# A change to a kernel

A Trainium2 kernel in Tile. Each change is traced through the code before it is run; then its result is given, and at the end why.

## The inputs

From the reference program:

~~~python
D_MODEL = 2048
BATCH = 1
SEQ = 512
DEPTH = 1
CHUNK = 64
N_META = 16
Q_BLOCK = 128
EPS = 1e-6
NEG_BIG = -1e30
MLA_HEADS = 8
Q_LORA = 512
KV_LORA = 512
NOPE_DIM = 128
ROPE_DIM = 64
V_DIM = 128
ROPE_THETA = 10000.0
SB_HEADS = 8
SB_HEAD_DIM = 128
A_WIDTH = MLA_HEADS * V_DIM
B_WIDTH = SB_HEADS * SB_HEAD_DIM
IN_SPLITS = (Q_LORA, KV_LORA, ROPE_DIM, B_WIDTH, B_WIDTH, B_WIDTH, D_MODEL, D_MODEL)
IN_COLS = sum(IN_SPLITS)
PEER_HEADS = 8
PEER_NKEYS = 128
PEER_N_EXPERTS = PEER_NKEYS * PEER_NKEYS
PEER_TOPK = 16
PEER_QDIM = 256
PEER_HALF = PEER_QDIM // 2
PEER_BLOCK = 128
kernel_name = "hybrid_mla_stickbreaking_peer_block"
_drawn_inputs = setup_inputs
def setup_inputs(seed: int = 0) -> dict:
    key = jax.random.key(seed)
    ks = jax.random.split(key, 20)
    f32 = jnp.float32
    def nrm(k, shape, scale):
        return jax.random.normal(k, shape, f32) * scale
    def gain(k, shape):
        return 1.0 + 0.05 * jax.random.normal(k, shape, f32)
    offsets = jax.random.randint(ks[1], (BATCH, 1), 0, 64) * CHUNK
    positions = (offsets + jnp.arange(SEQ, dtype=jnp.int32)[None, :]).astype(jnp.int32)
    return {
        "x": nrm(ks[0], (BATCH, SEQ, D_MODEL), 1.0),
        "positions": positions,
        "meta_tokens": nrm(ks[2], (N_META, D_MODEL), 1.0),
        "norm_mix_g": gain(ks[3], (DEPTH, D_MODEL)),
        "w_in": nrm(ks[4], (DEPTH, D_MODEL, IN_COLS), D_MODEL ** -0.5),
        "mla_q_norm_g": gain(ks[5], (DEPTH, Q_LORA)),
        "mla_w_uq": nrm(ks[6], (DEPTH, Q_LORA, MLA_HEADS * (NOPE_DIM + ROPE_DIM)), Q_LORA ** -0.5),
        "mla_kv_norm_g": gain(ks[7], (DEPTH, KV_LORA)),
        "mla_w_uk": nrm(ks[8], (DEPTH, KV_LORA, MLA_HEADS * NOPE_DIM), KV_LORA ** -0.5),
        "mla_w_uv": nrm(ks[9], (DEPTH, KV_LORA, MLA_HEADS * V_DIM), KV_LORA ** -0.5),
        "w_branch_a": nrm(ks[10], (DEPTH, A_WIDTH, D_MODEL), A_WIDTH ** -0.5),
        "w_branch_b": nrm(ks[11], (DEPTH, B_WIDTH, D_MODEL), B_WIDTH ** -0.5),
        "w_out": nrm(ks[12], (DEPTH, D_MODEL, D_MODEL), D_MODEL ** -0.5),
        "norm_ffn_g": gain(ks[13], (DEPTH, D_MODEL)),
        "peer_w_q": nrm(ks[14], (DEPTH, D_MODEL, PEER_HEADS * PEER_QDIM), D_MODEL ** -0.5),
        "peer_sub_keys": nrm(ks[15], (DEPTH, PEER_HEADS, 2, PEER_NKEYS, PEER_HALF), PEER_HALF ** -0.5),
        "peer_u": nrm(ks[16], (DEPTH, PEER_N_EXPERTS, D_MODEL), D_MODEL ** -0.5),
        "peer_v": nrm(ks[17], (DEPTH, PEER_N_EXPERTS, D_MODEL), 0.2),
        "final_norm_g": gain(ks[18], (D_MODEL,)),
    }
def setup_inputs(seed=0):
    import zlib
    import numpy as np
    out = dict(_drawn_inputs(seed))
    spreads = {}
    factors = {'mla_q_norm_g': 8.0, 'mla_kv_norm_g': 7.213, 'norm_ffn_g': 8.0}
    for name, (base, spread) in spreads.items():
        noise = np.random.default_rng([zlib.crc32(name.encode()), seed]).standard_normal(out[name].shape)
        drawn = base * np.exp(spread * noise) if base else spread * noise
        out[name] = __import__('jax').numpy.asarray(drawn.astype(out[name].dtype))
    for name, factor in factors.items():
        out[name] = (out[name] * factor).astype(out[name].dtype)
    return out
~~~

## The kernel

This version passes the check below. Parts that the changes do not touch are left out, as marked.

~~~python
import math
from contextlib import ExitStack
import numpy as np
import concourse.bass as bass
import concourse.tile as tile
from concourse import mybir
F32 = mybir.dt.float32
F32R = mybir.dt.float32r
BF16 = mybir.dt.bfloat16
F16 = mybir.dt.float16
I32 = mybir.dt.int32
U32 = mybir.dt.uint32
# ... lines 13 to 15 left out
PSUM = bass.MemoryType.PSUM
DRAM = bass.MemoryType.DRAM
NOSYNC = mybir.DependencyInfo(mybir.DependencyClass.NoSync, mybir.DependencyReason.DATA)
SYNC = mybir.DependencyInfo(mybir.DependencyClass.Sync, mybir.DependencyReason.DATA)
P = 128
D = 2048
KC = D // P
SEQ = 512
META = 16
LEN = SEQ + META
XW = 576
EPS = 1e-6
NEG = -1e30
H = 8
QL = 512
ROPE = 64
NK = 128
# ... lines 33 to 47 stand in the diff
STAY = (6, 7)
STEPS = [[(g, q) for q in ((0, 1, 2) if i % 2 == 0 else (3, 4, 5)) for g in (i - 1, i) if 0 <= g < NG] +
         [(i, q) for q in STAY if i < NG] for i in range(NG + 1)]
BLOCKS = [b for step in STEPS for b in step]
assert len(set(BLOCKS)) == len(BLOCKS) == 8 * NG
IN_SPLITS = (512, 512, 64, 1024, 1024, 1024, D, D)
OFFS = np.cumsum((0,) + IN_SPLITS)
CONST = {}
MIXER_CONST = ("perm", "freq", "sign", "halfpi")
EARLY_CONST = ("tri", "neg")
def _constants():
    p = np.arange(P)
    cols = {
# ... lines 61 to 67 left out
        "iota": np.arange(TOPK)[None, :] * np.ones((P, 1)),
        "first": np.where(np.arange(TOPK) < 4, 16 * np.arange(TOPK), 48 + 4 * np.arange(TOPK))[None, :] * np.ones((P, 1)),
# ... lines 70 to 74 left out
    for part in range(3):
        arrs, o = [], 0
        for k, v in cols.items():
            if part == (1 if k in MIXER_CONST else 2 if k in EARLY_CONST else 0):
                v = np.asarray(v, np.float64).astype(np.float32)
                CONST[k] = (part, o, o + v.shape[1])
                o += v.shape[1]
                arrs.append(v)
        out.append(np.ascontiguousarray(np.concatenate(arrs, axis=1)))
# ... lines 84 to 89 left out
SELECT = np.concatenate([np.arange(P)[:, None] * n // P == np.arange(n)[None, :] for n in NS[1:]], axis=1).astype(np.float32)
# ... lines 91 to 114 left out
def _layout(x, positions, meta_tokens, norm_mix_g, w_in, mla_q_norm_g, mla_w_uq, mla_kv_norm_g,
# ... lines 116 to 120 left out
    sub, u, v = f(peer_sub_keys)[0], f(peer_u)[0], f(peer_v)[0]
# ... lines 122 to 124 left out
    def half(w, hf):
# ... lines 126 to 163 left out
    ut = u.reshape(NK, NK, 2, 8, P).transpose(0, 2, 4, 3, 1).reshape(NK * 2, P, 1024)
    vb = v.reshape(NG, GRP, P, 8, 256).transpose(0, 3, 2, 1, 4).reshape(NG, 8, P, 1024)
    vb = np.stack([vb[b] for b in BLOCKS])
    xt = np.concatenate([f(meta_tokens), f(x)[0]], axis=0).T.reshape(KC, P, LEN)
    pos = np.concatenate([np.arange(META, dtype=np.int32), f(positions)[0].astype(np.int32)])
    gains = np.concatenate([f(g).reshape(-1, P).T for g in
                            (norm_mix_g, mla_q_norm_g, mla_kv_norm_g, norm_ffn_g, final_norm_g)], axis=1)
    c = np.ascontiguousarray
    return {"front": front, "ut": c(ut), "vb": c(vb), "u": c(u), "v": c(v), "xt": c(xt),
            "pos": c(pos[None]), "gains": c(gains), "mla_mask": MLA_MASK, "select": SELECT, "const": CONST_ARR[0], "const_m": CONST_ARR[1], "const_e": CONST_ARR[2],
            "iota": c(np.broadcast_to(np.arange(P, dtype=np.float32), (P, P)))}
def _two_pi_pieces(scale):
    out, rest = [], 2.0 * math.pi * scale
    for _ in range(4):
# ... lines 178 to 188 left out
def body(tc, nc, a, dbg=None):
    V, S, T, G, SP = nc.vector, nc.scalar, nc.tensor, nc.gpsimd, nc.sync
    top = ExitStack()
    cp = top.enter_context(tc.tile_pool(name="const", bufs=1, side="left"))
    wp = top.enter_context(tc.tile_pool(name="weights", bufs=3, side="left"))
    pp = top.enter_context(tc.tile_pool(name="psum", bufs=8, space=PSUM))
    dp = top.enter_context(tc.tile_pool(name="dram", bufs=1, space=DRAM))
    def ps_tile(name="ps"):
        return pp.tile([P, 512], F32, name=name, tag="ps")
    more = {"n": 0, "pool": None, "tails": None}
    def raw_half():
        return wp.tile([P, 1024], F32, name="wr", tag="wr", bufs=4)
    def wtile(src, eng=None, parts=False):
        more["n"] += 1
        raw = raw_half()
        if more["tails"] is not None and more["n"] % 5 in (1, 3):
            hi, lo = more["tails"][more["n"] % 5 // 2]
        else:
            w_ = more["pool"] if more["pool"] is not None and more["n"] % 4 == 0 else wp
            hi = w_.tile([P, 1024], F32R, name="wh", tag="wh")
            lo = w_.tile([P, 1024], F32R, name="wl", tag="wl")
        def load(s):
# ... lines 211 to 217 stand in the diff
        return hi, lo
    def front(name, m=0, hf=0, eng=None, parts=False):
        return wtile(a["front"][FIDX[(name, m, hf)]], eng, parts)
    def mm3(ps, wh, wl, xh, xl, start, stop):
        T.matmul(ps, wl, xh, start=start, stop=False)
        T.matmul(ps, wh, xl, start=False, stop=False)
        T.matmul(ps, wh, xh, start=False, stop=stop)
    def split(hi, lo, src, eng=None):
        S.activation(hi, src, AF.Copy)
        (eng or V).tensor_sub(lo, src, hi.bitcast(F32))
    def dump(name, ap):
        if dbg is not None and name in dbg:
            SP.dma_start(dbg[name], ap)
    def ln_exp(after=None):
        ins = S.preload_act_table_set("natural_log_exp_and_others")
        if after is not None:
            tc.add_manual_dep(ins.ins, after.ins.name, NOSYNC, reason="after the last function of another set")
# ... lines 235 to 243 left out
    gates = dp.tile([2, KC, P, SEQ], F32, name="gates")
    ht_d = dp.tile([KC, P, SEQ], F32, name="ht_d")
    gwb_d = dp.tile([NB, P], F32, name="gwb_d")
    eob_d = dp.tile([NB, P], I32, name="eob_d")
    xn_d = dp.tile([NB, D], F32, name="xn_d")
    h_d = dp.tile([NG, P, GRP, ND], F32, name="h_d")
    g_d = dp.tile([NG, P, NBT, GRP, TH], F32, name="g_d")
    def rstd(out, ssq, n, dim, pool, tags=("rs_v", "rs_r", "rs_t"), bufs=None):
        w = n // (2 if n > 512 else 1)
        for c0 in range(0, n, w):
            ps = ps_tile()
            T.matmul(ps[:, :w], ones, ssq[:, c0:c0 + w], start=True, stop=True)
            if tags is None:
# ... lines 257 to 262 left out
            S.activation(t, ps[:, :w], AF.Ln, scale=1.0 / dim, bias=C("eps"))
            V.tensor_scalar(v, ps[:, :w], 1.0 / dim, EPS, ALU.mult, ALU.add)
            S.activation(r0, t, AF.Exp, scale=-0.5)
# ... lines 266 to 280 left out
    lw = low.enter_context(tc.tile_pool(name="low", bufs=1, side="left", reuse_waits="tile"))
# ... lines 282 to 291 left out
    QC = [(META, SEQ)]
# ... lines 293 to 305 left out
    with tc.tile_pool(name="load", bufs=3, side="right") as lp:
        nil = lp.tile([P, SEQ], BF16, name="nil", bufs=1)
        G.memset(nil, 0.0)
        ps = ps_tile()
        for _ in range(9):
# ... lines 311 to 333 left out
        third = proj("cq", 2, QC)
        for c, raw in enumerate(raws):
            sq = S.activation(ssx if c == 0 else raw, raw, AF.Square)
            tc.add_manual_dep(sq.ins, more["xh"].ins.name, NOSYNC, reason="after the parts")
            if c:
                add = V.tensor_add(ssx, ssx, raw)
                tc.add_manual_dep(add.ins, more["xl"].ins.name, NOSYNC, reason="after the parts")
# ... lines 341 to 344 left out
    ap_ = stage.enter_context(tc.tile_pool(name="sba", bufs=1, side="right"))
# ... lines 346 to 350 left out
    def evac(dst, pss, cols):
        for ps, (c0, n) in zip(pss, cols):
            o = c0 - cols[0][0]
            ins = V.tensor_mul(dst[:, o:o + n], ps[:, :n], rx[:, c0:c0 + n])
# ... lines 355 to 407 left out
        for t0, n in ((0, 4), (4, 1)):
# ... lines 409 to 434 left out
        S.activation(ex, ex, AF.Ln, bias=ones[:, :1])
# ... lines 436 to 470 left out
        ps = ps_tile()
# ... lines 472 to 480 left out
    def gate(n):
        for _ in range(n):
            m, gi = gate_todo.pop(0)
            gt = ap_.tile([P, SEQ], F32, name="gt")
            ev = evac(gt, proj(("ga", "gb")[gi], m, QC), QC)
# ... lines 486 to 511 left out
        ln_exp(S.activation(cos_t, k0, AF.Sin, scale=-1.0, bias=C("halfpi")))
# ... lines 513 to 542 left out
    yp = yap.enter_context(tc.tile_pool(name="ya", bufs=1, side="right", reuse_waits="tile"))
# ... lines 544 to 547 left out
    lp = stage.enter_context(tc.tile_pool(name="mla", bufs=1, side="right", reuse_waits="tile"))
# ... lines 549 to 554 left out
    for hi, lo, raw in ((cqh, cql, cqs), (ckh, ckl, ckvs)):
# ... lines 556 to 573 left out
    lq = stage.enter_context(tc.tile_pool(name="rotary", bufs=1, side="left", reuse_waits="tile"))
# ... lines 575 to 632 left out
        (ps,) = lora(qk["w"][0], hj, cqh, cql, [(0, SEQ)])
        split(qnh, qnl, ps)
        yield
        for ps, (c0, n) in zip(lora(qk["w"][1], hj, ckh, ckl, KCOLS), KCOLS):
# ... lines 637 to 639 left out
    def mla_s(h):
# ... lines 641 to 644 left out
        for i in range(4):
# ... lines 646 to 664 left out
            for pi, (c0, n) in enumerate(parts):
                S.activation(pt[:, o + c0:o + c0 + n], pss[pi][:, :n], AF.Exp, bias=nb, scale=at_scale,
                             accum_out=sm[:, pi:pi + 1])
# ... lines 668 to 677 left out
        py = ps_tile()
# ... lines 679 to 712 left out
    for h in range(H):
# ... lines 714 to 719 left out
        run(*([mla_s(h + 1)] if h + 1 < H else []), *([mla_p(h + 2)] if h + 2 < H else []), mla_y(h))
    stage.close()
    hgs = ExitStack()
    stage = ExitStack()
    sp2 = stage.enter_context(tc.tile_pool(name="branch", bufs=1, side="right"))
    ys = [(yah, yal)]
    for n, y in (("b", yb),):
        yh_ = sp2.tile([P, H, SEQ], F32R, name=f"yh_{n}")
        yl_ = sp2.tile([P, H, SEQ], F32R, name=f"yl_{n}")
        for h in range(H):
            split(yh_[:, h], yl_[:, h], y[:, h])
        ys.append((yh_, yl_))
    mixer.close()
    merge = ExitStack()
    bp = merge.enter_context(tc.tile_pool(name="merge", bufs=1, side="left"))
    mgh = bp.tile([P, KC, SEQ], F32R, name="mgh")
    mgl = bp.tile([P, KC, SEQ], F32R, name="mgl")
    for m in range(KC):
        acc = []
        for name, yh_, yl_, gi in (("wa", *ys[0], 0), ("wb", *ys[1], 1)):
            gt = sp2.tile([P, SEQ], F32, name="g2", bufs=4)
            SP.dma_start(gt, gates[gi, m])
            wh, wl = front(name, m)
            ps = ps_tile()
            for k in range(8):
                s = slice(k * P, (k + 1) * P)
                mm3(ps, wh[:, s], wl[:, s], yh_[:, k], yl_[:, k], k == 0, k == 7)
            sg = S.activation(gt, gt, AF.Sigmoid)
            V.tensor_mul(gt, gt, ps)
            acc.append(gt)
        G.tensor_add(acc[0], acc[0], acc[1])
        split(mgh[:, m], mgl[:, m], acc[0])
    ln_exp(sg)
    stage.close()
    yap.close()
    xp_ = top.enter_context(tc.tile_pool(name="natural", bufs=1, side="right"))
    xg = xp_.tile([P, D], F32, name="xg")
    xgb = xp_.tile([P, D], F32, name="xgb")
    hgp = hgs.enter_context(tc.tile_pool(name="hg", bufs=1, side="right"))
    hgh = hgp.tile([P, KC, SEQ], F32R, name="hgh")
    hgl = hgp.tile([P, KC, SEQ], F32R, name="hgl")
# ... lines 761 to 767 stand in the diff
            pt_ = ps_tile()
            for j, (x_, w) in enumerate(((xg, P), (xgb, NB))):
                T.transpose(pt_[:w, j * P:(j + 1) * P], gr[:, j, :w], ident)
                S.activation(x_[:w, m * P:(m + 1) * P], pt_[:w, j * P:(j + 1) * P], AF.Copy)
        for m in range(KC):
            xr = op.tile([P, SEQ], F32, name="xr", bufs=3)
            SP.dma_start(xr, a["xt"][m][:, META:])
            ps = ps_tile()
            for hf in range(2):
                wh, wl = front("wo", m, hf)
                for k in range(8):
                    s = slice(k * P, (k + 1) * P)
                    kk = hf * 8 + k
                    mm3(ps, wh[:, s], wl[:, s], mgh[:, kk], mgl[:, kk], kk == 0, kk == KC - 1)
            V.tensor_add(xr, xr, ps)
            S.dma_start(ht_d[m], xr)
            gm = gain("ffn")[:, m:m + 1]
            if m == KC - 1:
                sq = op.tile([P, SEQ], F32, name="hsq")
                S.activation(sq, xr, AF.Square)
                V.tensor_add(rh_, rh_, sq)
            S.activation(hgh[:, m], xr, AF.Copy, scale=gm)
            V.scalar_tensor_tensor(hgl[:, m], xr, gm, hgh[:, m].bitcast(F32), ALU.mult, ALU.subtract)
            if m < KC - 1:
                sq = rh_ if m == 0 else op.tile([P, SEQ], F32, name="hsq")
                G.tensor_mul(sq, xr, xr)
                if m:
                    G.tensor_add(rh_, rh_, sq)
            gr = op.tile([P, 2, P], F32, name="gr") if m < KC - 1 else gr_last
            V.tensor_scalar(gr[:, 0], xr[:, TA:], gm, None, ALU.mult)
            V.tensor_scalar(gr[:, 1, :NB], xr[:, ND:TA], gm, None, ALU.mult)
            late.append((m, gr))
            if m:
                natural(*late.pop(0))
    last_natural = late.pop(0)
    merge.close()
    if dbg is not None and "h1" in dbg:
        SP.dma_start(dbg["h1"], ht_d)
    rt = ExitStack()
    rp = rt.enter_context(tc.tile_pool(name="routes", bufs=1, side="left"))
    act = rp.tile([P, P], F32, name="act")
    gw_all = rp.tile([P, 4, P], F32, name="gw_all")
    eo = rp.tile([P, P], I32, name="eo")
    actb = rp.tile([P, NB], F32, name="actb")
    gwb = rp.tile([P, NB], F32, name="gwb")
    eob = rp.tile([P, NB], I32, name="eob")
    stage = ExitStack()
    rk = stage.enter_context(tc.tile_pool(name="rank", bufs=1, side="right"))
    lists = rk.tile([P, D], F32, name="lists")
    v1, i1 = (lists[:, c * D // 2:(c + 1) * D // 2].rearrange("p (t h k) -> p t h k", t=4, h=16) for c in range(2))
    i1 = i1.bitcast(U32)
    def top16(vals, idx, src, n):
        wk = rk.tile([P, NK], F32, name="wk")[:, :n]
        V.max(vals[:, :8], src)
        V.max_index(idx[:, :8], vals[:, :8], src)
        V.match_replace(wk, vals[:, :8], src, -3.0e38)
        V.max(vals[:, 8:], wk)
        V.max_index(idx[:, 8:], vals[:, 8:], wk)
    iota = C("iota")
    sh2 = [P, H, TOPK]
# ... lines 828 to 836 stand in the diff
        shp = [P, 2, TOPK, TOPK]
        tv = pool.tile([P, H, TOPK], F32, name="tv", bufs=1)
        ef = keys[ti] = pool.tile([P, 2, H, TOPK], F32, name="ef", bufs=1)
        for h0 in range(0, H, n):
            hs = slice(2 * h0, 2 * (h0 + n))
            vv, ii = (t[:, ti, hs].rearrange("p (h c) k -> p h c k", c=2) for t in (v1, i1))
            i1f = pool.tile([P, 4, 2, TOPK], F32, name="i1f", bufs=1)[:, :n]
            V.tensor_copy(i1f, ii)
            cand = pool.tile([P, 512], F32, name="cand", bufs=1)[:, :n * 112].rearrange("p (h x) -> p h x", x=112)
            for x0, a0, na, nb in ((0, 0, 4, 16), (64, 4, 12, 4)):
                V.tensor_tensor(cand[:, :, x0:x0 + na * nb].rearrange("p h (a b) -> p h a b", b=nb),
                                vv[:, :, 0, a0:a0 + na, None].to_broadcast([P, n, na, nb]),
                                vv[:, :, 1, None, :nb].to_broadcast([P, n, na, nb]), ALU.add)
            step = pool.tile([P, 4, TOPK], F32, name="step", bufs=1)[:, :n]
            V.tensor_copy(step[:, :, :1], i1f[:, :, 0, :1])
            V.tensor_sub(step[:, :, 1:], i1f[:, :, 0, 1:], i1f[:, :, 0, :TOPK - 1])
            yield
            tp = pool.tile([P, 4, TOPK], U32, name="tp", bufs=1)[:, :n]
            for h in range(n):
                top16(tv[:, h0 + h], tp[:, h], cand[:, h], 112)
                yield
            pf, pb = (pool.tile([P, 4, TOPK], F32, name=x, bufs=1)[:, :n] for x in ("pf", "pb"))
            tmp = pool.tile([P, 512], F32, name="tmp", tag="cand", bufs=1)[:, :2 * n * TOPK]
            tmp = tmp.rearrange("p (c h k) -> p c h k", c=2, k=TOPK)
# ... lines 861 to 866 left out
            V.scalar_tensor_tensor(p12, pf, 64.0, p12, ALU.is_ge, ALU.mult)
            V.tensor_sub(pb, pb, p12)
            yield
            for c, (place, table, op_) in enumerate(((pf, C("first"), ALU.is_ge), (pb, iota, ALU.is_equal))):
                for h in range(0, n, 2):
                    oh = pool.tile([P, 512], F32, name="oh", tag="cand", bufs=1).rearrange("p (h k a) -> p h k a", h=2, k=TOPK)
                    key = step[:, h:h + 2] if c == 0 else i1f[:, h:h + 2, 1]
                    V.tensor_tensor(oh, place[:, h:h + 2, :, None].to_broadcast(shp), table[:, None, None, :].to_broadcast(shp), op_)
                    yield
                    V.tensor_tensor(oh, oh, key[:, :, None, :].to_broadcast(shp), ALU.mult)
# ... lines 877 to 887 stand in the diff
        sm = pool.tile([P, H], F32, name="gsum", bufs=1)
        V.reduce_sum(sm, gw, axis=AX.X)
# ... lines 890 to 900 stand in the diff
            wh, wl = wtile(a["ut"][2 * e + hf])
            for kc in range(8):
                s = slice(kc * P, (kc + 1) * P)
                kk = hf * 8 + kc
# ... lines 905 to 912 stand in the diff
            G.dma_start(t, ht_d[len(raws)][:, :ND])
            raws.append(t)
        sk = {}
        def scores(hc, qh, ql):
            ps = ps_tile()
            skh, skl = sk["now"]
            s = slice(hc % 8 * P, (hc % 8 + 1) * P)
            for ti in range(4):
                t = slice(ti * P, (ti + 1) * P)
                mm3(ps[:, t], qh[:, t], ql[:, t], skh[:, s], skl[:, s], True, True)
            sc = sp_.tile([P, 4, NK], F32, name="sc")
            S.activation(sc, ps.rearrange("p (t n) -> p t n", n=NK), AF.Copy)
            for ti in (3, 2, 0, 1):
                top16(v1[:, ti, hc], i1[:, ti, hc], sc[:, ti], NK)
            if hc % 4 == 3:
                for _ in range(10):
                    next(early, None)
        late = []
        wq = {(0, hf): front("wq", 0, hf, G if hf else V) for hf in range(2)}
        for _ in range(KC):
            raw_in()
        for hc in range(16):
            ps = ps_tile()
            for hf in range(2):
                wh, wl = wq.pop((hc, hf)) if (hc, hf) in wq else front("wq", hc, hf, G if hf else V)
                for k in range(8):
                    s = slice(k * P, (k + 1) * P)
                    kk = hf * 8 + k
                    mm3(ps, wh[:, s], wl[:, s], hgh[:, kk], hgl[:, kk], kk == 0, kk == KC - 1)
                    if (hc, kk) == (0, 3):
                        rstd(rh_, rh_, SEQ, D, sp_, ("qf", "sc", "sc"))
            qh = sp_.tile([P, SEQ], F32R, name="pqh")
            ql = sp_.tile([P, SEQ], F32R, name="pql")
            qf = sp_.tile([P, SEQ], F32, name="qf")
            if hc == 0:
                for hf in range(2):
                    wq[1, hf] = front("wq", 1, hf)
                for m in range(KC):
                    V.scalar_tensor_tensor(raws[m], raws[m], gain("ffn")[:, m:m + 1], rh_[:, :ND], ALU.mult, ALU.mult)
# ... lines 952 to 957 stand in the diff
                S.dma_start(xn_d, xgb[:NB])
            split(qh, ql, qf)
            late.append((hc, qh, ql))
            if hc == 1:
                V.memset(rh_[:, :ND], 1.0)
            if hc == 4:
# ... lines 964 to 979 stand in the diff
                skl = sp_.tile([P, 1024], F32R, name="skl", bufs=1)
# ... lines 981 to 992 stand in the diff
    SP.dma_start(iota_f, a["iota"])
    iota_b = gr_last[:, 0].bitcast(F16).rearrange("p (k t) -> p k t", t=2)
    S.activation(iota_b, iota_f[:, :, None].to_broadcast([P, P, 2]), AF.Copy)
    keys_b = gr_last[:, 1].bitcast(F16).rearrange("p (c t) -> p c t", c=2)
    more_oh = up.tile([P, 2, 2, P, 2], F16, name="more_oh", bufs=1)
    ohs = [x[:, i] for x in (rh_.bitcast(F16).rearrange("p (i c k t) -> p i c k t", i=2, c=2, t=2), more_oh) for i in range(2)]
    wos = up.tile([P, 4, 2, P, 2], F16, name="wos", bufs=1)
    piece = more_oh.rearrange("p i c k t -> p (i c k t)")[:, :P]
    wt_low = up.tile([P, P], F32, name="wt_low", bufs=1)
    def after_gelu(ins):
        if "gelu" in more:
            tc.add_manual_dep(ins.ins, more["gelu"].ins.name, NOSYNC, reason="not before its block")
    def gates_of(ti):
        ef = keys[ti]
        ps = ps_tile()
        for j, src in enumerate((ef[:, 0].rearrange("p h k -> p (h k)"), ef[:, 1].rearrange("p h k -> p (h k)"),
                                 gw_all[:, ti])):
            T.transpose(ps[:, j * P:(j + 1) * P], src, ident)
        S.activation(keys_b, ps[:, :2 * P].rearrange("p (c t) -> p c t", c=2), AF.Copy)
        w, rest = ps[:, 2 * P:3 * P], ps[:, 3 * P:]
        V.tensor_scalar(piece, w, GW, None, ALU.mult)
        wt = gw_all[:, ti], wt_low
        V.tensor_copy(wt[0], piece)
        V.scalar_tensor_tensor(rest, w, GW, wt[0], ALU.mult, ALU.subtract)
# ... lines 1017 to 1019 left out
        n = min(P, ND - ti * P)
        m = n // 2
        for p in range(m + 5):
            q0 = p - 4
            if q0 >= 0 and q0 % 2 == 0 and q0 < m:
                bank = ps_tile()
                for q in range(q0, min(q0 + 2, m)):
                    for t in range(2):
                        o = ((q - q0) * 2 + t) * P
                        for c in (1, 0):
                            T.matmul(bank[:, o:o + P], ohs[q % 4][:, 1, :, t], wos[:, q % 4, c, :, t],
                                     start=c == 1, stop=c == 0)
                banks.append((bank, ti * P + 2 * q0, min(4, n - 2 * q0)))
            if p < m:
                V.tensor_tensor(ohs[p % 4], keys_b[:, :, None, 2 * p:2 * p + 2].to_broadcast([P, 2, P, 2]),
                                iota_b[:, None].to_broadcast([P, 2, P, 2]), ALU.is_equal)
            yield
            gate_out()
            if p < m:
                for t in range(2):
                    for c in range(2):
# ... lines 1041 to 1047 stand in the diff
                return
            ps, tok, w = banks.pop(0)
            b, o = tok // TB, tok % TB
            if o == 0:
                gb["now"] = [vi.tile([P, TB // TH, NK // 2, TH], F32, name="gb", tag="gin") for _ in range(2)]
            for hf, half in enumerate(gb["now"]):
# ... lines 1054 to 1060 stand in the diff
    def routing():
        for ti in (2, 0, 1):
            yield from route(ti, 4, rk)
            routed.append(ti)
            while routed:
                yield
    def gating():
        for _ in range(NT):
            while not routed:
                yield
            g_ = gates_of(routed[0])
            next(g_)
            routed.pop()
            yield
            yield from g_
        while banks:
            gate_out(1)
            yield
        gs["gated"] = True
# ... lines 1080 to 1142 stand in the diff
    held = {}
    def group_in(g):
        if g not in held:
            ht = hin_tile()
            SP.dma_start(ht, h_d[g])
            held[g] = [ht, group_g(g)]
# ... lines 1149 to 1156 stand in the diff
            row_step(more["lo"], 7 if gs["six"] is not None and gs["six"] + 5 <= n < OWN - 7 else 5 if n < OWN - 5 else 3)
    more["tails"] = [(Tail(hgh, k), Tail(hgl, k)) for k in (0, 8)]
    for e in range(NK):
        g = e // GRP
        if e == NK // 2:
            spread_rows()
        if e == NK - 4:
            assert next(steps, steps) is steps and next(gate_steps, steps) is steps
            assert gs["done"] >= OWN
            group_in(0)
        def beside(hf):
            next(gate_steps, None)
            if hf == 0:
# ... lines 1170 to 1177 stand in the diff
                beside(hf)
        else:
            ps = u_products(e, beside)
        hb = up.tile([P, ND], F32, name="hb")
        more["gelu"] = S.activation(hb, ps[:, :ND], AF.Gelu)
        S.dma_start(h_d[g][:, e % GRP], hb)
        if e == NK - 2:
            gated(*held[0])
            parts = {0: [vi.tile([P, D], F32R, name=x, tag=t)[:, :GRP * ND].rearrange("p (j t) -> p j t", t=ND)
                         for x, t in (("vah", "gin"), ("val", "hin"))]}
            split(*parts[0], held.pop(0)[0])
        if e == NK - 1:
            group_in(1)
        rows_due(e + 0.5)
    assert gs["done"] == NU
    more["tails"] = None
    stage.close()
    hgs.close()
    fin = ExitStack()
    ap2 = fin.enter_context(tc.tile_pool(name="acc", bufs=1, side="right", reuse_waits="tile"))
    vp = fin.enter_context(tc.tile_pool(name="vp", bufs=2, side="left", reuse_waits="tile"))
    more["pool"] = fin.enter_context(tc.tile_pool(name="weights_v", bufs=1, side="left", reuse_waits="tile"))
# ... lines 1200 to 1205 stand in the diff
        for c0 in range(0, KC, 8):
            ps = ps_tile()
            for c in range(8):
                T.matmul(ps[:, c * n:(c + 1) * n], y(c0 + c), sel, start=True, stop=True)
            V.tensor_add(acc[:, c0:c0 + 8, cols], acc[:, c0:c0 + 8, cols],
                         ps[:, :8 * n].rearrange("p (c t) -> p c t", t=n))
    def group_split(g):
        parts[g] = [vp.tile([P, GRP, ND], F32R, name=x, bufs=3) for x in ("vah", "val")]
        split(*parts[g], held.pop(g)[0])
    n = 0
    gs["pool"] = vp
    ssf = ap2.tile([P, SEQ], F32, name="ssf")
    rf = ap2.tile([P, SEQ], F32, name="rf")
    def fin_add(c, t0, t1, first):
        t = slice(t0, t1)
        sq = ssf if first else vp.tile([P, SEQ], F32, name="fsq", bufs=1)
        S.activation(sq[:, t], acc[:, c, t], AF.Square)
        if not first:
            V.tensor_add(ssf[:, t], ssf[:, t], sq[:, t])
    def fin_out(t0, t1):
        sc = vp.tile([P, D], F32, name="sc", tag="row", bufs=1).rearrange("p (k t) -> p k t", t=SEQ)
        rstd(rf[:, t0:t1], ssf[:, t0:t1], t1 - t0, D, [sc[:, k] for k in range(3)], None)
        for c0, n in ((0, 1), (1, 2), (3, 3), (6, 3), (9, 3), (12, 2), (14, 1), (15, 1)):
            for c in range(c0, c0 + n):
                V.scalar_tensor_tensor(acc[:, c, t0:t1], acc[:, c, t0:t1], gain("fin")[:, c:c + 1],
                                       rf[:, t0:t1], ALU.mult, ALU.mult)
            SP.dma_start(a["out"][c0:c0 + n, :, t0:t1].rearrange("k p t -> p k t"), acc[:, c0:c0 + n, t0:t1])
    banks_of, begun, done = {}, {STAY[0] * 2 + c for c in range(4)}, []
    def residual(c, dst, t):
        ld = S.dma_start(dst, ht_d[c][:, t])
        tc.add_manual_dep(ld.ins, more["last"].ins.name, NOSYNC, reason="keeps the loads spread")
    at = 0
    for i, step in enumerate(STEPS):
        if i == NG - 1:
            assert gs["done"] == len(todo)
            ln_exp(more["last"])
            gather_sums(lambda c: xgb[:, c * P:(c + 1) * P], BC[1], select[:, :NS[1]])
            for c in range(0, KC, 4):
                ps = ps_tile()
                for j in range(4):
                    T.transpose(ps[:, j * P:(j + 1) * P], xg[:, (c + j) * P:(c + j + 1) * P], ident)
                V.tensor_add(acc[:, c:c + 4, TA:], acc[:, c:c + 4, TA:], ps.rearrange("p (j t) -> p j t", t=P))
                for j in range(4):
                    fin_add(c + j, ND, SEQ, c + j == 0)
        for qi, (g, q8) in enumerate(step):
            wh, wl = wtile(a["vb"][at])
            at += 1
            if i + 1 < NG and qi == QM:
                gated(*held[i + 1])
            if qi == 0 and 3 <= i < 15:
                hres = vp.tile([P, ND], F32, name="hres", bufs=1)
                residual(i - 3, hres, slice(0, ND))
# ... lines 1258 to 1266 stand in the diff
            if qi == 6 and 3 <= i < 15:
                follows(V.tensor_add(acc[:, i - 3, :ND], acc[:, i - 3, :ND], hres), "not before its load is due")
            if i + 1 < NG and qi == (QS if i else 4):
                group_split(i + 1)
                if i + 2 < NG:
                    group_in(i + 2)
            for dc in range(2):
                c = q8 * 2 + dc
                goes_on = c in banks_of
                stays = g < NG - 1 and (q8 in STAY or (g + 1, q8) in step)
                ps = banks_of.pop(c) if goes_on else ps_tile()
                ah, al = parts[g]
                for j in range(GRP):
                    s = slice(j * 256 + dc * P, j * 256 + (dc + 1) * P)
                    mm3(ps[:, :ND], wh[:, s], wl[:, s], ah[:, j], al[:, j], j == 0 and not goes_on,
                        j == GRP - 1 and not stays)
                if stays:
                    banks_of[c] = ps
                    mark = more["lo"]
                elif c not in begun:
                    begun.add(c)
                    mark = V.tensor_copy(acc[:, c, :ND], ps[:, :ND])
                else:
                    mark = V.tensor_add(acc[:, c, :ND], acc[:, c, :ND], ps[:, :ND])
                n += 1
                while gs["done"] < len(todo) and gs["done"] - NU <= np.interp(n, *PACE_V):
                    row_step(mark, 4)
                if i >= NG - 1 and not stays:
                    fin_add(c, 0, ND, not done)
                    done.append(c)
            if (i, qi) == (NG - 1, 2):
                fin_out(ND, SEQ)
    assert sorted(done) == list(range(KC))
    fin_out(0, ND)
    fin.close()
    rt.close()
    top.close()
def kernel(**inputs):
# ... lines 1305 to 1310 left out
    aps["out"] = nc.dram_tensor("out", (KC, P, SEQ), F32, kind="ExternalOutput").ap()
# ... lines 1312 to 1316 left out
~~~

## The check

Each version is built for the chip and then run in the instruction-level simulator with its race detector on. The run must end, and the outputs must be finite and agree with the reference within bounds. A version can fail by a data race, a semaphore race, a deadlock, NaN or inf, wrong values, a read of memory that it has not written, or a refusal by the build. The simulator fills memory that was never written with NaN and refuses most reads of bytes that still belong to an earlier tile. Tile gives a tile its slot at its first write; tiles of one tag take their slots in the order in which the code first writes them, while other ready work may be reordered; a deadlock over slots is found when the kernel is built. The race detector takes semaphore waits and drains, with what follows from them, as order. Queue order serves between TensorE's matmuls and transposes, except in the row-tile case below; on another engine it does not order a compute instruction's write after an earlier compute instruction's read, whatever the distance. It also counts as data races, when nothing orders them, two engines on one PSUM bank and 32-partition quadrant, reads included; two matmuls from different row tiles of one tiling mode into one bank and quadrant; and two Pool instructions in which different Q7 cores both read or both write the same 16 partitions, the cores being counted from each operand's start partition. A wait on an engine's compute instruction covers its earlier compute instructions. Most reads of SBUF or PSUM bytes last written under another tensor's name are refused, padding included.

## Change 1, to the kernel above

~~~diff
--- before.py
+++ after.py
@@ -33,15 +33,15 @@
 NE = NK * NK
 TOPK = 16
 TA = SEQ - P
-NS = 128, 32, 16
-NB = NS[1] + NS[2]
+NS = 128, 32, 16, 8
+NB = sum(NS[1:])
 ND = TA - NB
-BC = slice(ND, ND + NS[2]), slice(ND + NS[2], TA)
+BO = [sum(NS[i + 1:]) for i in range(len(NS))]
+BC = [slice(ND + BO[i], ND + BO[i] + n) for i, n in enumerate(NS)]
 NT = 3
 GRP = 4
 TB, TH = 32, 16
-NBT = ND // TH
-assert ND % TH == 0
+NBT = -(-ND // TH)
 GW = 32768.0
 QM, QS = 3, 5
 NG = NK // GRP
@@ -211,7 +211,9 @@
             SP.dma_start(raw[:, s], src[:, s])
             r = raw[:, s].rearrange("p (k c) -> p k c", c=P) if isinstance(hi, Tail) else raw[:, s]
             more["last"] = S.activation(hi[:, s], r, AF.Copy)
-            more["lo"] = (eng or V).tensor_sub(lo[:, s], r, hi[:, s].bitcast(F32))
+            sub = (eng or V).tensor_sub(lo[:, s], r, hi[:, s].bitcast(F32))
+            if eng is not G:
+                more["lo"] = sub
         if parts:
             return hi, lo, load
         load(slice(0, 1024))
@@ -761,7 +763,7 @@
     rh_ = hgp.tile([P, SEQ], F32, name="rh_")
     gr_last = hgp.tile([P, 2, P], F32, name="gr_last")
     rcol = hgp.tile([P, 1], F32, name="rcol")
-    rcolb = hgp.tile([P, 2], F32, name="rcolb")
+    rcolb = hgp.tile([P, 4], F32, name="rcolb")
     with tc.tile_pool(name="outp", bufs=2, side="right") as op:
         late = []
         def natural(m, gr):
@@ -828,9 +830,10 @@
     er = rk.tile([P, P], I32, name="er")
     keys = {}
     def spread_rows():
-        for o, t0, n in ((0, NS[2], NS[1]), (NS[1], 0, NS[2])):
+        for (o, _), t0, n in zip(cuts, BO[1:], NS[1:]):
             for to, src in ((eob, eob_d), (gwb, gwb_d)):
                 SP.dma_start(to[:, o:o + n], src[t0:t0 + n].rearrange("t (r k) -> (t r) k", r=P // n))
+    cuts = [(sum(NS[1:i]), sum(NS[1:i + 1])) for i in range(1, len(NS))]
     def copies(dst, t0, n):
         SP.dma_start(dst, xn_d[t0:t0 + n, None, :].to_broadcast([n, P // n, D]))
     def route(ti, n, pool):
@@ -877,11 +880,10 @@
                     yield
                     V.reduce_sum(ef[:, c, h0 + h:h0 + h + 2], oh, axis=AX.X)
                     yield
-        e_ = pool.tile([P, H, TOPK], F32, name="e_", bufs=1)
-        V.scalar_tensor_tensor(e_, ef[:, 0], float(NK), ef[:, 1], ALU.mult, ALU.add)
-        ev = e_.rearrange("p h k -> p (h k)")
-        if ti == 3:
-            V.tensor_copy(eo, ev)
+            if ti == 3:
+                e_ = pool.tile([P, n, TOPK], F32, name="e_", bufs=1)
+                V.scalar_tensor_tensor(e_, ef[:, 0, h0:h0 + n], float(NK), ef[:, 1, h0:h0 + n], ALU.mult, ALU.add)
+                V.tensor_copy(eo[:, h0 * TOPK:(h0 + n) * TOPK], e_.rearrange("p h k -> p (h k)"))
         gw = gw_all[:, ti].rearrange("p (h k) -> p h k", k=TOPK)
         V.tensor_tensor(gw, tv, tv[:, :, :1].to_broadcast(sh2), ALU.subtract)
         S.activation(gw, gw, AF.Exp)
@@ -890,11 +892,75 @@
         V.reciprocal(sm, sm)
         V.tensor_tensor(gw, gw, sm[:, :, None].to_broadcast(sh2), ALU.mult)
         if ti == NT - 1:
-            V.tensor_copy(er, ev)
+            e_ = pool.tile([P, H, TOPK], F32, name="e_", bufs=1)
+            V.scalar_tensor_tensor(e_, ef[:, 0], float(NK), ef[:, 1], ALU.mult, ALU.add)
+            V.tensor_copy(er, e_.rearrange("p h k -> p (h k)"))
             b0 = ND - (NT - 1) * P
             SP.dma_start(eob_d, er[b0:])
             SP.dma_start(gwb_d, gw_all[b0:, NT - 1])
     early = route(3, 2, rk)
+    NR = sum(NS)
+    slots = [[(i, k) for k in range(n)] for i, n in enumerate(NS)]
+    NU = 200
+    todo = [("u", *s) for i in range(3) for s in slots[i]]
+    todo += [("v", *s) for s in slots[0][:NU - NR]] + [("u", *s) for s in slots[3]]
+    todo += [("v", *s) for s in slots[3] + slots[0][NU - NR:NU - NR + 44] + slots[2] + slots[0][NU - NR + 44:] + slots[1]]
+    PACE = (0, 14, 60, 124, NK - 0.5), (11, 26, 94, 194.5, NU)
+    PACE_V = (0, 64, 488), (0, 20, 2 * NR - NU)
+    OWN = NU - 9
+    xs, ys = [xg, xgb, lists, lists], [xg, xgb]
+    acts = [act] + [actb[:, a:b] for a, b in cuts]
+    gws = [gw_all[:, 3]] + [gwb[:, a:b] for a, b in cuts]
+    eos = [eo] + [eob[:, a:b] for a, b in cuts]
+    rcols = [rcol] + [rcolb[:, j:j + 1] for j in range(len(cuts))]
+    gs = {"sent": 0, "done": 0, "pool": None, "gated": False, "six": None, "third": False, "x": 1, "rows": None, "vi": None}
+    rows = {}
+    def send():
+        n = gs["sent"]
+        src, part, k = todo[n]
+        if gs["gated"] and gs["six"] is None:
+            gs["six"] = n
+        if gs["vi"] is None:
+            tag = "rows"
+        elif n < OWN and gs["six"] is not None:
+            tag = ("rows", "hin", "gin", "rows", "hin", "gin", "rows")[(n - gs["six"]) % 7]
+        else:
+            tag = ("rows", "hin")[n % 5 % 2] if n < OWN else "rows"
+        if tag != "rows":
+            row = gs["vi"].tile([P, D], F32, name="row", tag=tag)
+        elif gs["pool"] is not None and n % 4 == 0:
+            row = gs["pool"].tile([P, D], F32, name="row", bufs=1)
+        else:
+            row = gs["rows"].tile([P, D], F32, name="row")
+        G.indirect_dma_start(out=row, out_offset=None, in_=a[src],
+                             in_offset=bass.IndirectOffsetOnAxis(ap=eos[part][:, k:k + 1], axis=0))
+        rows[n] = row
+        gs["sent"] += 1
+    def row_step(mark, lead):
+        n = gs["done"]
+        while gs["sent"] < min(len(todo), n + lead):
+            send()
+        (src, part, k), row = todo[n], rows.pop(n)
+        w = acts[part][:, k:k + 1]
+        if src == "u":
+            assert part < 2 or gs["x"] == part
+            ins = V.scalar_tensor_tensor(row, row, 1.0, xs[part], ALU.mult, ALU.mult, accum_out=w)
+        else:
+            y = ys[min(part, 2)]
+            if part > 1:
+                row = row.rearrange("p (c d) -> p c d", d=P)
+            if k == 0:
+                ins = V.tensor_scalar(y, row, w, None, ALU.mult)
+            else:
+                ins = V.scalar_tensor_tensor(y, row, w, y, ALU.mult, ALU.add)
+        tc.add_manual_dep(ins.ins, mark.ins.name, NOSYNC, reason="keeps the gathers spread")
+        gs["done"] += 1
+        if gs["done"] == sum(NS[:3]) + 8:
+            gs["x"] = 3
+            copies(lists, BO[3], NS[3])
+        if src == "u" and k == NS[part] - 1:
+            S.activation(acts[part], acts[part], AF.Gelu, scale=rcols[part])
+            V.tensor_mul(acts[part], acts[part], gws[part])
     def u_products(e, beside=lambda hf: None):
         ps = ps_tile()
         for hf in range(2):
@@ -905,8 +971,9 @@
                 mm3(ps[:, :ND], wh[:, s], wl[:, s], hgh[:, kk, :ND], hgl[:, kk, :ND], kk == 0, kk == KC - 1)
             beside(hf)
         return ps
-    with tc.tile_pool(name="score", bufs=2, side="left") as sp_, \
-            tc.tile_pool(name="normed", bufs=KC, side="right") as xn:
+    normed = ExitStack()
+    xn = normed.enter_context(tc.tile_pool(name="normed", bufs=KC, side="left"))
+    with tc.tile_pool(name="score", bufs=2, side="right") as sp_:
         raws = []
         def raw_in():
             t = xn.tile([P, ND], F32, name="xn")
@@ -952,6 +1019,8 @@
             if hc == 1:
                 for m in range(KC):
                     split(hgh[:, m, :ND], hgl[:, m, :ND], raws[m])
+                normed.close()
+                gs["rows"] = rt.enter_context(tc.tile_pool(name="rows", bufs=3, side="left"))
             V.tensor_mul(qf, ps, rh_)
             if hc == 0:
                 natural(*last_natural)
@@ -964,16 +1033,16 @@
                 pt_ = ps_tile()
                 rr = sp_.tile([P, 4, NK], F32, name="sc")
                 T.transpose(pt_[:, :P], rh_[:, TA:], ident)
-                for j, (t, n) in enumerate(zip((BC[1], BC[0]), NS[1:])):
+                for j, (t, n) in enumerate(zip(BC[1:], NS[1:])):
                     V.tensor_copy(rr[:, j].rearrange("p (t r) -> p t r", r=P // n), rh_[:, t, None].to_broadcast([P, n, P // n]))
                     T.transpose(pt_[:, (j + 1) * P:(j + 2) * P], rr[:, j], ident)
                 V.tensor_copy(rcol, pt_[:, :1])
-                for j in range(2):
+                for j in range(len(NS) - 1):
                     V.tensor_copy(rcolb[:, j:j + 1], pt_[:, (j + 1) * P:(j + 1) * P + 1])
             if hc:
                 scores(*late.pop(0))
             if hc == 1:
-                copies(xgb, NS[2], NS[1])
+                copies(xgb, BO[1], NS[1])
             if hc % 8 == 0:
                 wr_ = raw_half()
                 skh = sp_.tile([P, 1024], F32R, name="skh", bufs=1)
@@ -981,12 +1050,17 @@
                 SP.dma_start(wr_, a["front"][FIDX[("sub", hc // 8, 0)]])
                 split(skh, skl, wr_)
                 sk["now"] = (skh, skl)
+            if hc == 4:
+                for _ in range(3):
+                    send()
+            if hc > 4:
+                row_step(more["lo"], 3)
         ahead = u_products(0)
         scores(*late.pop(0))
     vi = rt.enter_context(tc.tile_pool(name="vi", bufs=2, side="left"))
+    gs["vi"] = vi
     def hin_tile():
         return vi.tile([P, D], F32, name="hin", tag="hin")[:, :GRP * ND].rearrange("p (j t) -> p j t", t=ND)
-    rw = rt.enter_context(tc.tile_pool(name="rows", bufs=3, side="left"))
     up = stage.enter_context(tc.tile_pool(name="up", bufs=2, side="left"))
     gb = {}
     iota_f = raw_half()[:, :P]
@@ -1041,7 +1115,6 @@
                         after_gelu(S.activation(wos[:, p % 4, c, :, t], ohs[p % 4][:, 0, :, t], AF.Copy,
                                                 scale=wt[c][:, 2 * p + t:2 * p + t + 1]))
     banks = []
-    gs = {"sent": 0, "done": 0, "pool": None, "gated": False, "six": None, "third": False}
     def gate_out(hold=3):
         for _ in range(min(2, len(banks))):
             if banks[0][1] % TB == 0 and len(banks) < hold:
@@ -1054,7 +1127,7 @@
                 after_gelu(S.activation(half[:, o // TH, :, o % TH:o % TH + w],
                                         ps.rearrange("p (t f i) -> p f i t", t=4, f=2)[:, hf, :, :w], AF.Copy,
                                         scale=1.0 / GW))
-                if (o + w) % TH == 0:
+                if (o + w) % TH == 0 or tok + w == ND:
                     G.dma_start(g_d[hf * NG // 2:(hf + 1) * NG // 2, :, tok // TH].rearrange("g p j t -> p g (j t)"),
                                 half[:, o // TH].rearrange("p (g j) t -> p g (j t)", j=GRP))
     routed = []
@@ -1080,63 +1153,8 @@
     for _ in early:
         pass
     steps, gate_steps = routing(), gating()
-    NR = sum(NS)
-    slots = [[(i, k) for k in range(n)] for i, n in enumerate(NS)]
-    todo = [("u", *s) for i in range(3) for s in slots[i]]
-    todo += [("v", *s) for s in slots[0][:8] + slots[2] + slots[0][8:] + slots[1]]
-    NU = NR + 8
-    PACE = (2, 14, 60, 124, NK - 0.5), (0, 10, 76, 178.5, NU)
-    PACE_V = (0, 64, 488), (0, 20, 2 * NR - NU)
-    OWN = 175
-    xs, ys = [xg, xgb, lists], [xg, xgb]
-    acts = [act, actb[:, :NS[1]], actb[:, NS[1]:]]
-    gws = [gw_all[:, 3], gwb[:, :NS[1]], gwb[:, NS[1]:]]
-    eos = [eo, eob[:, :NS[1]], eob[:, NS[1]:]]
-    rcols = [rcol, rcolb[:, :1], rcolb[:, 1:]]
-    rows = {}
-    def send():
-        n = gs["sent"]
-        src, part, k = todo[n]
-        if gs["gated"] and gs["six"] is None:
-            gs["six"] = n
-        if n < OWN and gs["six"] is not None:
-            tag = ("rows", "hin", "gin", "rows", "hin", "gin", "rows")[(n - gs["six"]) % 7]
-        else:
-            tag = ("rows", "hin")[n % 5 % 2] if n < OWN else "rows"
-        if tag != "rows":
-            row = vi.tile([P, D], F32, name="row", tag=tag)
-        elif gs["pool"] is not None and n % 4 == 0:
-            row = gs["pool"].tile([P, D], F32, name="row", bufs=1)
-        else:
-            row = rw.tile([P, D], F32, name="row")
-        G.indirect_dma_start(out=row, out_offset=None, in_=a[src],
-                             in_offset=bass.IndirectOffsetOnAxis(ap=eos[part][:, k:k + 1], axis=0))
-        rows[n] = row
-        gs["sent"] += 1
-    def row_step(mark, lead):
-        n = gs["done"]
-        while gs["sent"] < min(len(todo), n + lead):
-            send()
-        (src, part, k), row = todo[n], rows.pop(n)
-        w = acts[part][:, k:k + 1]
-        if src == "u":
-            assert part < 2 or gs["third"]
-            ins = V.scalar_tensor_tensor(row, row, 1.0, xs[part], ALU.mult, ALU.mult, accum_out=w)
-        else:
-            y = ys[part]
-            if part == 2:
-                row = row.rearrange("p (c d) -> p c d", d=P)
-            if k == 0:
-                ins = V.tensor_scalar(y, row, w, None, ALU.mult)
-            else:
-                ins = V.scalar_tensor_tensor(y, row, w, y, ALU.mult, ALU.add)
-        tc.add_manual_dep(ins.ins, mark.ins.name, NOSYNC, reason="keeps the gathers spread")
-        gs["done"] += 1
-        if src == "u" and k == NS[part] - 1:
-            S.activation(acts[part], acts[part], AF.Gelu, scale=rcols[part])
-            V.tensor_mul(acts[part], acts[part], gws[part])
     def group_g(g):
-        gt = vi.tile([P, D], F32, name="gin", tag="gin")[:, :GRP * ND]
+        gt = vi.tile([P, D], F32, name="gin", tag="gin")[:, :NBT * GRP * TH]
         gt = gt.rearrange("p (b j t) -> p b j t", j=GRP, t=TH)
         SP.dma_start(gt, g_d[g])
         return gt
@@ -1149,8 +1167,11 @@
     def follows(ins, what):
         tc.add_manual_dep(ins.ins, more["lo"].ins.name, NOSYNC, reason=what)
     def gated(h, g):
-        q = h.rearrange("p j (b t) -> p b j t", t=TH)
-        follows(V.tensor_mul(q, q, g), "not before its loads are due")
+        n = ND // TH
+        q = h[:, :, :n * TH].rearrange("p j (b t) -> p b j t", t=TH)
+        follows(V.tensor_mul(q, q, g[:, :n]), "not before its loads are due")
+        q = h[:, :, n * TH:]
+        follows(V.tensor_mul(q, q, g[:, n, :, :ND - n * TH]), "not before its loads are due")
     def rows_due(pos):
         while gs["done"] < np.interp(pos, PACE[0], PACE[1]):
             n = gs["done"]
@@ -1170,8 +1191,8 @@
                 rows_due(e)
             for _ in range(hf if e < 8 else 1 if e < 24 or e % 2 else hf):
                 if next(steps, steps) is steps and not gs["third"]:
-                    gs["third"] = True
-                    copies(lists, 0, NS[2])
+                    gs["third"], gs["x"] = True, 2
+                    copies(lists, BO[2], NS[2])
         if e == 0:
             ps = ahead
             for hf in range(2):
@@ -1200,6 +1221,7 @@
     acc = ap2.tile([P, KC, SEQ], F32, name="acc")
     ys.append(acc[:, :, TA:])
     select = ap2.tile([P, NB], F32, name="select")
+    last_sums = ap2.tile([P, KC, NS[3]], F32, name="last_sums")
     SP.dma_start(select, a["select"])
     def gather_sums(y, cols, sel):
         n = cols.stop - cols.start
@@ -1258,9 +1280,16 @@
                 residual(i - 3, acc[:, i - 3, ND:TA], slice(ND, TA))
             if qi == 0 and 15 <= i < 19:
                 residual(i - 3, acc[:, i - 3, :TA], slice(0, TA))
+            if (i, qi) == (5, 0):
+                assert NU + NS[3] < gs["done"] and gs["sent"] < NU + NS[3] + 44
+                ps = ps_tile()
+                for c in range(KC):
+                    T.matmul(ps[:, c * NS[3]:(c + 1) * NS[3]], acc[:, c, TA:], select[:, cuts[2][0]:], start=True, stop=True)
+                V.tensor_copy(last_sums, ps[:, :KC * NS[3]].rearrange("p (c t) -> p c t", t=NS[3]))
             if (i, qi) == (20, 0):
-                assert gs["done"] > NU + NS[2]
-                gather_sums(lambda c: acc[:, c, TA:], BC[0], select[:, NS[1]:])
+                assert gs["done"] > NU + NS[3] + 44 + NS[2]
+                gather_sums(lambda c: acc[:, c, TA:], BC[2], select[:, cuts[1][0]:cuts[1][1]])
+                V.tensor_add(acc[:, :, BC[3]], acc[:, :, BC[3]], last_sums)
             if qi in (0, 3) and 21 <= i < 29:
                 c = 2 * (i - 21) + qi // 3
                 residual(c, acc[:, c, TA:], slice(TA, SEQ))
~~~

### Trace

1. The hunks in order.
- Constants: `NS` gains 8, so NB = 56 and ND = 384-56 = 328. `BO` = [56, 24, 8, 0]. `BC` = 384:512, 352:384, 336:352, 328:336. `NBT` = 21.
- `wtile`: `more["lo"]` no longer takes a Pool instruction.
- `rcolb` grows to 4 columns.
- `spread_rows` and `cuts` = (0,32), (32,48), (48,56).
- `route`: the write of `eo` moves into the `h0` loop, and `er` gets its own `e_`.
- The row machinery (`todo`, `send`, `row_step`) moves up. NU = 200, OWN = 191, and `xs`/`ys` change.
- `normed` goes left and closes at hc 1, `score` goes right, and pool `rows` opens at hc 1.
- hc 4: the `rcolb` columns. Also `send()` three times at hc 4 and `row_step` from hc 5.
- `gs["vi"] = vi`, and the old `rw` goes.
- `gate_out`: DMA also when `tok + w == ND`.
- `group_g` and `gated`: 21 blocks, the last one of 8 columns.
- `gs["x"]`, `last_sums`, and the gathering at (5,0) and (20,0).

2. Constants. `b0` = 328-256 = 72, so `er[72:]` has 56 rows, which equals `eob_d`'s NB. `SELECT` is built over `NS[1:]`, giving 32+16+8 = 56 columns in the order of `cuts`. For n = 8, `copies` puts each token on 16 partitions, and `select` maps p to p*8//128 = p//16. The rearrange with r = 16 gives k = 8. `copies(xgb, BO[1], 32)` reads `xn_d[24:56]`, tokens 352:384, the same as `BC[1]`. These agree.

3. Order of `todo`. There are 176 u rows, then 16 v rows of part 0 (176 to 191), 8 u rows of part 3 (192 to 199), 8 v rows of part 3, 44 v, 16 v of part 2, 68 v and 32 v: 368 = 2*184. `gs["x"] = 3` is set at done = 184, after u part 2 has ended at 176 and before row 192. `ys[2]` (`acc`) is first used at row 200, after `assert gs["done"] == NU`, and `acc` exists by then. Closed.

4. The assertions. Before i = 5 there are 5+4*8 = 37 blocks, so n = 74. The interpolation gives 20+10*148/424 = 23.5, so done = 224 and sent is at most 227. `NU + NS[3]` = 208 < 224 and 227 < 252 hold. Before i = 20 there are 157 blocks, n = 314, value 107.3, done = 308 > 268. At i = 31, n = 490 and done = 368. All hold.

5. `last_sums`: is the accumulator saved before part 2 overwrites it? The matmuls at (5,0) read `acc[:, c, TA:]` before row 252 (k == 0 of part 2) is written in the code, and Tile orders the later write. The output is [128, 8] per c, 16*8 = 128 fp32 columns in one bank. Four banks of `STAY` are open and this takes a fifth of eight. VectorE evacuates it into SBUF. The add at (20,0) comes after the residual loads of i = 3 to 18. Closed.

6. Early sends: who writes `eo[:, 0:3]` before the three `send()` calls at hc 4? In loop trip hc = 0 `late` gets item 0 and nothing is popped. Trip 1 pops 0 and trip 4 pops 3. So `scores(3, ...)` runs in trip 4, just before the sends, and makes the first `for _ in range(10): next(early, None)`.

7. Yields of `early = route(3, 2, rk)` in its first pair, n = 2:
- after `step`: 1;
- after each `top16` of `cand`, two heads: 2 and 3;
- after `V.tensor_sub(pb, pb, p12)`: 4;
- c = 0, one trip of `range(0, 2, 2)`: after the comparison 5, after the multiply 6, after `reduce_sum` 7;
- c = 1: 8, 9, 10.

The lines 861 to 866 are left out. Any yield in them could only raise the count. The tenth `next` therefore stops at or before the yield behind the last `V.reduce_sum`. The new `if ti == 3:` block, with `V.tensor_copy(eo[:, h0 * TOPK:(h0 + n) * TOPK], ...)`, follows that yield and needs at least an eleventh `next`.

8. Is there another call that advances `early` by then? The printed ones are the loop in `scores` at `hc % 4 == 3` and `for _ in early: pass` behind the pools. The next ten calls come with `scores(7)`, in trip 8. Trip 4 meanwhile executes `G.indirect_dma_start(... in_offset=bass.IndirectOffsetOnAxis(ap=eos[part][:, k:k + 1], axis=0))` with `eos[0]` = `eo` and k = 0, 1, 2. No write of `eo` is in the program before these reads. Trips 5 to 7 add more gathers. Since Tile takes dependencies from the order in which the code issues accesses, the later `tensor_copy` is a write after these reads, not their producer. The offsets are read from bytes never written under `eo`, so the finding is a read of unwritten memory, with meaningless row indices as its consequence.

9. `gate_out` with ND = 328: what does the last DMA read? For ti = 2, n = 72 and m = 36. The last bank has q0 = 34, tok = 324, w = 4. Tokens 320 and 324 give o = 0 and 4, so the third `gb` pair has only `half[:, 0, :, 0:8]` written by the ScalarE copies. `tok + w == ND` then fires `G.dma_start(g_d[..., 20] ..., half[:, o // TH]...)`, which reads all 16 values of t. Columns 8:16 have no writer: no memset stands among the printed lines of `gate_out`. Order (2, 0, 1) makes this the third pair under tag `gin`, which has two slots, so the bytes still belong to an earlier `gb` tile. `gated` later uses only `:ND - n * TH` = 8 columns, which protects the values but not this read. A second fault of the same kind, certain but much later.

10. `gated` shapes. The first multiply takes [P, 20, 4, 16] on both sides. The second takes `h[:, :, 320:]` and `g[:, 20, :, :8]`, both [P, 4, 8]. `group_g` takes 21*4*16 = 1344 columns of 2048. Fine.

11. Pools. `normed` sits on top of the left side and closes before `rows` opens. Its last readers, the splits at hc 1, come before `normed.close()`. `score` is on top of the right side. `rt` holds routes, rows and vi, and `stage` holds `up` above them and closes first. `rows` takes 3*8192 = 24576 bytes against the 16*1312 = 20992 of `normed`, while `score` leaves the left side. The rest of the total cannot be formed. With three slots and lead 3, each new row waits for the row product before it, which was issued earlier. No cycle shows.

12. `row_step` at hc 5 uses `xg`, completed by `natural(*last_natural)` at hc 0, and writes `act`, whose scale `rcol` is needed only at k = 127. `more["lo"]` is on VectorE after the `wtile` hunk. Closed.

13. Weighing. Arithmetic, order of rows, PSUM banks and assertions hold. The gathers sent at hc 4 use `eo` at least one generator step before its first write, on every schedule. The unwritten half of gate block 20 would be refused later. Both point to the same class. The remaining doubt is whether the builder itself objects to a tile read before its first write. The forecast is a failure by reading memory that was not written, first at the offsets of the gathers.

Verdict before the run: it reads memory that it has not written, or goes out of bounds (chance of passing: 4 in 100).

### Result

The version read memory that it had not written, or went out of bounds.

~~~text
RuntimeError: Attempt to read data for sbuf tensor eo_10643 (id: 1170) accessed memory that's potentially conflicting with
  - mgh_8206 (line 737, 
~~~

## Trying a fix

Steps 6 to 8 found it: `eo_10643` is the offset tile the hc 4 gathers read unwritten, over bytes of `mgh_8206` (line 737; message cut there). The pair's `eo` copy must come before its last yield, since another `next` enters unscored heads. Step 9's half block needs filling too.

~~~diff
--- before.py
+++ after.py
@@ -880,9 +880,9 @@
                     yield
                     V.reduce_sum(ef[:, c, h0 + h:h0 + h + 2], oh, axis=AX.X)
-                    yield
-            if ti == 3:
-                e_ = pool.tile([P, n, TOPK], F32, name="e_", bufs=1)
-                V.scalar_tensor_tensor(e_, ef[:, 0, h0:h0 + n], float(NK), ef[:, 1, h0:h0 + n], ALU.mult, ALU.add)
-                V.tensor_copy(eo[:, h0 * TOPK:(h0 + n) * TOPK], e_.rearrange("p h k -> p (h k)"))
+                    if ti == 3 and c == 1 and h == n - 2:
+                        e_ = pool.tile([P, n, TOPK], F32, name="e_", bufs=1)
+                        V.scalar_tensor_tensor(e_, ef[:, 0, h0:h0 + n], float(NK), ef[:, 1, h0:h0 + n], ALU.mult, ALU.add)
+                        V.tensor_copy(eo[:, h0 * TOPK:(h0 + n) * TOPK], e_.rearrange("p h k -> p (h k)"))
+                    yield (h0 + h + 2 if c else None)
         gw = gw_all[:, ti].rearrange("p (h k) -> p h k", k=TOPK)
         V.tensor_tensor(gw, tv, tv[:, :, :1].to_broadcast(sh2), ALU.subtract)
@@ -993,6 +993,6 @@
                 top16(v1[:, ti, hc], i1[:, ti, hc], sc[:, ti], NK)
             if hc % 4 == 3:
-                for _ in range(10):
-                    next(early, None)
+                while next(early) != hc // 4 * 2 + 2:
+                    pass
         late = []
         wq = {(0, hf): front("wq", 0, hf, G if hf else V) for hf in range(2)}
@@ -1129,4 +1129,6 @@
                                         scale=1.0 / GW))
                 if (o + w) % TH == 0 or tok + w == ND:
+                    if (o + w) % TH:
+                        V.memset(half[:, o // TH, :, (o + w) % TH:], 0.0)
                     G.dma_start(g_d[hf * NG // 2:(hf + 1) * NG // 2, :, tok // TH].rearrange("g p j t -> p g (j t)"),
                                 half[:, o // TH].rearrange("p (g j) t -> p g (j t)", j=GRP))
~~~

The generator now reports a finished pair after its `eo` columns are issued, so `scores(3)` supplies columns 0 to 31 whatever yields the left-out lines hold. Trips 4 to 15 send only 13 gathers. The memset fills columns 8 to 15 of block 20 in both halves before the DMA reads them, so `g_d` is whole. No tile is added. What may remain is a race or misreading in the newly reached part, which the first fault hid. Chance of passing: 80 in 100.

The patched version passed the check.

The pass confirms that the offsets now have a writer. It does not prove the `V.memset` alone, and the patched version was not run on a chip. The patch cures the fault and gives up no part of the change. "must come before its last yield" holds only while the sends stay at hc 4: starting them in trip 8, after `scores(7)`, would also serve by the printed yields, with fewer early gathers; no run tried it. The `while` loop covers left-out yields without guessing them.

## Why change 1 failed

The rule comes from the check: most reads of SBUF or PSUM bytes last written under another tensor's name are refused, and a write that the code issues later cannot supply an earlier read. Before the change, `for _ in early: pass` stood ahead of every `send`.

A chip would be harmed: leftover bytes would serve as row indices, giving wrong rows or invalid addresses, which the Trainium skill's page on debugging hangs lists as a cause of aborted DMAs.

The trace in hindsight. The forecast was right and by the real cause: steps 6 to 8 decided it. One detail of step 8 is loose: "Trips 5 to 7 add more gathers" holds only for trips 6 and 7. In trip 5 `done` is 0, `sent` is 3 and the lead is 3, so nothing is sent; trips 6 and 7 send one each. Step 7 left open the unprinted lines 861 to 866, and the runs do not settle them, since the patched `while` loop in `scores` stops at the finished pair for any number of yields there. The doubt in step 13 about a build refusal is settled: the message came as a refused data read. Step 9's second fault was not reached by the failing run. The patched version fills those columns before the DMA, but no run tested that fault alone.

To carry over. When a consumer is moved ahead of the point where a generator is drained, count the generator's yields up to the write and compare them with the `next` calls made before the first read. A write placed after the last yield that those calls reach has not been issued.
